# A change to a kernel

A Trainium2 kernel in Tile. Each change is traced through the code before it is run; then its result is given, and at the end why.

## The inputs

From the reference program:

~~~python
D_MODEL = 1024
BATCH = 1
SEQ = 256
DEPTH = 1
CHUNK = 64
CONV_DIM = D_MODEL
CONV_WIDTH = 31
GLA_HEADS = 4
GLA_DK = D_MODEL // 2
GLA_DV = D_MODEL
GLA_HK = GLA_DK // GLA_HEADS
GLA_HV = GLA_DV // GLA_HEADS
GATE_RANK = 16
GATE_TAU = 16.0
N_GROUPS = 8
EXPERTS_PER_GROUP = 8
N_EXPERTS = N_GROUPS * EXPERTS_PER_GROUP
TOP_K = 2
D_EXPERT = D_MODEL // 2
MOE_BLOCK = 128
LN_EPS = 1e-5
RMS_EPS = 1e-6
DEEPNORM_ALPHA = (2.0 * DEPTH) ** 0.25
DEEPNORM_BETA = (8.0 * DEPTH) ** -0.25
IN_SPLITS = (CONV_DIM, CONV_DIM, GLA_DK, GLA_DK, GLA_DV, GLA_DV, GATE_RANK, D_MODEL, D_MODEL)
D_IN_PROJ = sum(IN_SPLITS)
PLE_DIM = 256
EPS = 1e-6
LRU_WIDTH = 1024
LRU_BLOCKS = 8
LRU_BLOCK = LRU_WIDTH // LRU_BLOCKS
LRU_CONV = 4
LRU_C = 8.0
N_HEADS = 8
HEAD_DIM = 128
N_KV_HEADS = 2
GROUP = N_HEADS // N_KV_HEADS
ATTN_WIDTH = N_HEADS * HEAD_DIM
KV_WIDTH = N_KV_HEADS * HEAD_DIM
IDX_HEADS = 8
IDX_DIM = 64
TOPK_MAX = 256
Q_BLOCK = 128
N_BUCKETS = 32
MAX_DISTANCE = 128
D_FF = 3072
def setup_inputs(seed=0):
    out = dict(first_inputs(seed))
    for name, value in second_inputs(seed + 1).items():
        if name != "x":
            out[name + "_2"] = value
    return out
def setup_inputs(seed=0):
    import zlib
    import numpy as np
    out = dict(_drawn_inputs(seed))
    spreads = {}
    factors = {'b_in': 3.885,
     'conv_b': 3.681,
     'conv_ln_g': 2.86,
     'conv_ln_b': 5.34,
     'b_conv_out': 4.132,
     'b_gate_up': 3.554,
     'gla_norm_g': 3.708,
     'b_router_group': 6.873,
     'b_router_expert': 7.423,
     'lru_conv_b_2': 4.165,
     'lru_ba_2': 64.0,
     'lru_bx_2': 43.147,
     'q_norm_2': 8.0,
     'k_norm_2': 8.0,
     'ffn_conv_b_2': 8.0,
     'ple_norm_2': 7.568}
    for name, (base, spread) in spreads.items():
        noise = np.random.default_rng([zlib.crc32(name.encode()), seed]).standard_normal(out[name].shape)
        drawn = base * np.exp(spread * noise) if base else spread * noise
        out[name] = __import__('jax').numpy.asarray(drawn.astype(out[name].dtype))
    for name, factor in factors.items():
        out[name] = (out[name] * factor).astype(out[name].dtype)
    return out
~~~

## The kernel

This version passes the check below. Parts that the changes do not touch are left out, as marked.

~~~python
import math
from contextlib import ExitStack
import numpy as np
import concourse.bass as bass
import concourse.tile as tile
from concourse import mybir
F32 = mybir.dt.float32
F32R = mybir.dt.float32r
I32 = mybir.dt.int32
U32 = mybir.dt.uint32
AF = mybir.ActivationFunctionType
ALU = mybir.AluOpType
AX = mybir.AxisListType
PSUM = bass.MemoryType.PSUM
T = 256
D = 1024
P = 128
KC = D // P
NT = T // P
# ... lines 20 to 23 left out
N_EXP = 64
CAP = 32
N_BLK = 16
N_POS = 63
# ... lines 28 to 43 left out
VEC = {}
# ... lines 45 to 88 left out
def layout(inp):
# ... lines 90 to 100 left out
    parts = []
# ... lines 102 to 114 left out
    wm = np.empty((N_EXP, 6, P, 2, 1024), np.float32)
# ... lines 116 to 119 left out
    w2 = g["w_in_2"][0]
    lx, lg, qq, kk, vv, qi, ki, wi, ga, gb = np.split(w2, np.cumsum([1024, 1024, 1024, 256, 256, 512, 64, 8, 1024])[:9], axis=1)
    ga, lb = _wT(ga), _wT(g["w_lru_br_2"][0])
    parts = [_wT(lx), _wK(np.concatenate([kk, vv], 1)), _wT(qq), _wT(qi), _wT(lg),
# ... lines 124 to 131 left out
    wab = np.concatenate([g["lru_wa_2"][0], g["lru_wx_2"][0]], 0)
    out["wab"] = np.ascontiguousarray(wab.transpose(1, 0, 2)).reshape(P, 16 * P)
    pT = g["p_2"][0, 0].T.reshape(2, P, T).transpose(1, 0, 2).reshape(P, 2 * T)
    wp = g["w_ple_proj_2"][0].reshape(2, P, 2, 512).transpose(2, 1, 0, 3).reshape(2, P, D)
    out["wpp"] = np.ascontiguousarray(np.concatenate([wp, np.stack([pT, pT])], 2))
    out["rel"] = np.ascontiguousarray(g["rel_bias_2"])
    vec = {
# ... lines 139 to 144 left out
        "fconv_w": g["ffn_conv_w_2"][0], "fconv_b": g["ffn_conv_b_2"][0], "ln1_b": g["ln1_b"][0], "ln1_g": g["ln1_g"][0], "mix_norm": g["mix_norm_2"][0],
    }
    out["vec"] = np.ascontiguousarray(np.concatenate([_pcol(vec[n]) for n in VEC], 1))
    row = {
# ... lines 149 to 151 left out
        "ffn_norm": g["ffn_norm_2"][0], "ple_norm": g["ple_norm_2"][0],
# ... lines 153 to 157 left out
class Part:
    def __init__(self, ts, i):
        self.ts, self.i = ts, i
# ... lines 161 to 167 stand in the diff
def nop():
    pass
class Builder:
    def __init__(self, tc, I, ctx):
        self.tc, self.nc, self.I = tc, tc.nc, I
# ... lines 173 to 175 left out
        self.after, self.ready, self.held = None, [], []
# ... lines 177 to 180 left out
        self.ring = pool(name="ring", bufs=N_RING[0])
# ... lines 182 to 187 left out
        self.x1 = self.cpool.tile([P, NT, D], F32, tag="x1", name="x1")
        self.pa, self.pb = pool(name="pa", bufs=1), pool(name="pb", bufs=1)
        self.gain = self.cpool.tile([P, D], F32, tag="gain", name="gain")
    def nm(self, s):
        self.n += 1
        return f"{s}_{self.n}"
    def t(self, pool, shape, tag, dt=F32, bufs=None):
        kw = {} if bufs is None else {"bufs": bufs}
        return pool.tile(shape, dt, tag=tag, name=self.nm(tag), **kw)
    def ps(self):
        return self.t(self.psum, [P, 512], "ps")
    def v(self, name, i=0, n=1):
        o, _ = VEC[name]
        return self.vec[:, o + i:o + i + n]
    def c(self, name):
        o, n = CON[name]
        return self.con[:, o:o + n]
    def row(self, pool, name, tag=None, n=None, bufs=None):
        o, w = ROW[name]
        t = self.t(pool, [P, w], tag or name, bufs=bufs)
        self.nc.sync.dma_start(t, self.I["row"][0:1, o:o + w].to_broadcast([P, w]))
        return t
    def spread_row(self, t, name):
        nc = self.nc
        o, w = ROW[name]
        nc.scalar.dma_start(t[0:1, :], self.I["row"][0:1, o:o + w])
        def part(c):
            ps = self.ps()
# ... lines 216 to 225 stand in the diff
        self.nc.sync.dma_start(w, src)
        return w
    def next_w(self):
        self.wi += 1
        if self.ready:
            return self.ready.pop(0)
        return self.load(self.W[self.wi - 1])
    def pump(self, n=None):
        if n is None:
# ... lines 235 to 239 left out
        for _ in range(min(n, len(self.bg))):
            self.bg.pop(0)()
    def split(self, src, shape, pool, tag="hl"):
        nc = self.nc
        hi = self.t(pool, shape, tag + "h", F32R, bufs=3)
        lo = self.t(pool, shape, tag + "l", F32R, bufs=2)
        n = 2 if self.wi == 1 else 1
        lo_after, self.lo_after = self.lo_after, None
        def late(i):
            r = self.after[i] if self.after is not None else lo_after if i else None
            return self.tc.issue_after(r.ins) if r is not None else ExitStack()
        for i in range(n):
            ks = slice(i * shape[1] // n, (i + 1) * shape[1] // n)
            with late(0):
                nc.scalar.copy(hi[:, ks], src[:, ks])
            with late(1):
                nc.vector.tensor_tensor(lo[:, ks], src[:, ks], hi[:, ks].bitcast(F32), ALU.subtract)
        self.pump(self.npump)
        return hi, lo
    def weights(self, k):
        v = lambda a: a.rearrange("p (k c) -> p k c", k=k)
        if self.held:
            hi, lo = self.held.pop(0)
# ... lines 263 to 274 stand in the diff
    def proj_T(self, n, xh, xl, evac, j0=0):
        nc = self.nc
        for j in range(j0, j0 + n):
            whole = self.wi in self.whole
            fresh = bool(self.held)
            if not whole:
                hi, lo = self.weights(8)
            ps = self.ps().rearrange("p (m t) -> p m t", m=2)
            if whole:
                w = self.next_w().rearrange("p (k c) -> p k c", k=8)
                self.pump(self.npump)
                for m in range(2):
                    for k in range(8):
                        nc.tensor.matmul(ps[:, m, :], w[:, k, m * P:(m + 1) * P], self.xt[:, k, :], start=(k == 0), stop=(k == 7))
                    if m == 0:
                        self.pump(self.npump)
                evac(j, ps)
                continue
            for m in range(2):
                o = ps[:, m, :]
                ms = slice(m * P, (m + 1) * P)
                hh = [(hi, xh, k) for k in range(8)]
                hl = [(hi, xl, k) for k in range(8)]
                lh = [(lo, xh, k) for k in range(8)]
                seq = hh + lh + hl if fresh else [p for q in zip(hh, hl) for p in q] + lh
                for i, (w, y, k) in enumerate(seq):
                    nc.tensor.matmul(o, w[:, k, ms], y[:, k, :], start=(i == 0), stop=(i == 23))
# ... lines 302 to 313 stand in the diff
            for k in range(8):
                nc.tensor.matmul(ps, hi[:, k, ms], xh.both(k), start=(k == 0), stop=(k == 7), skip_group_check=True)
            o = ps[:, :T]
            for k in range(8):
                nc.tensor.matmul(o, lo[:, k, ms], xh[:, k, :], start=False, stop=(k == 7), skip_group_check=True)
            if m == 0:
                self.pump(self.npump)
            nc.scalar.copy(e[:, m, :], ps[:, T:])
            nc.vector.tensor_tensor(e[:, m, :], o, e[:, m, :], ALU.add)
        evac(j, e)
    def proj_tok(self, nk, xh, xl, evac, ahead=False):
        nc = self.nc
        pss = [self.ps() for _ in range(NT)]
        for kg in range(nk):
            hi, lo = self.weights(4)
            for t in range(NT):
                ts = slice(t * P, (t + 1) * P)
                for i in range(4):
                    k = 4 * kg + i
                    nc.tensor.matmul(pss[t], xh[:, k, ts], hi[:, i, :], start=(k == 0), stop=False)
                    nc.tensor.matmul(pss[t], xl[:, k, ts], hi[:, i, :], start=False, stop=False)
                for i in range(4):
                    k = 4 * kg + i
                    nc.tensor.matmul(pss[t], xh[:, k, ts], lo[:, i, :], start=False, stop=(k == 4 * nk - 1))
                if t == 0:
                    self.pump(self.npump)
                    if ahead and kg == nk - 1:
                        self.split_ahead()
# ... lines 342 to 348 left out
    def ln_stats(self, st, t, c, y):
        self.nc.vector.bn_stats(st[:, t, c, :], y)
    def norm_gain(self, st, t, y, out, g):
# ... lines 352 to 356 left out
        for c in range(2):
            cs = slice(c * 512, (c + 1) * 512)
            r = nc.vector.scalar_tensor_tensor(out[:, cs], y[c], mv[:, 0:1], g[:, cs], ALU.subtract, ALU.mult)
        return rs, r
    def norm_end(self, out, rs, b):
        for c in range(2):
            cs = slice(c * 512, (c + 1) * 512)
            self.nc.vector.scalar_tensor_tensor(out[:, cs], out[:, cs], rs, b[:, cs], ALU.mult, ALU.add)
    def setup(self):
        nc, I = self.nc, self.I
# ... lines 367 to 376 left out
        self.wsm = self.t(cp, [P, KC, 88], "wsm")
# ... lines 378 to 385 left out
    def block1(self):
        nc, I, tc = self.nc, self.I, self.tc
        self.W, self.wi = I["w1"], 0
        ident = self.c("ident")
        with ExitStack() as es:
            self.hl = es.enter_context(tc.tile_pool(name="hl1", bufs=3, side="right"))
            late = es.enter_context(tc.tile_pool(name="late", bufs=2, side="right"))
            front = es.enter_context(ExitStack())
            self.moe_ctx = ExitStack()
            s = self.s1 = self.moe_ctx.enter_context(tc.tile_pool(name="s1", bufs=5))
            self.g8 = self.moe_ctx.enter_context(tc.tile_pool(name="g8", bufs=4))
            g4 = front.enter_context(tc.tile_pool(name="g4", bufs=1))
            def s8(shape, dt=F32):
                return self.t(s, shape, "w", dt)
# ... lines 400 to 408 left out
            xh, xl = s8([P, KC, T], F32R), s8([P, KC, T], F32R)
# ... lines 410 to 458 left out
            acc = self.t(self.pa, [P, 8, T], "w")
# ... lines 460 to 468 left out
            pa = {}
            def ev_g(j, o):
                sg = e2([P, 2, T])
# ... lines 472 to 486 left out
            def ev_q(j, o):
# ... lines 488 to 500 left out
            for c in range(2):
                cs = slice(c * 512, (c + 1) * 512)
                self.proj_tok(2, xh, xl, lambda t, o: nc.vector.tensor_tensor(vt[:, t, cs], o, bv[:, cs], ALU.add))
            oh, ol = self.t(late, [P, 8, T], "m", F32R), self.t(late, [P, 8, T], "m", F32R)
            states, pso, rso = [], {}, {}
            def state(t, hp):
                if hp == 0:
                    states.extend([q4([P, 4, 256]) for _ in range(2)])
                pss = [self.ps() for _ in range(2)]
# ... lines 510 to 515 left out
                for b in range(2):
                    n = 2 * t + b
                    st, ps = states[n], pss[b]
# ... lines 519 to 541 left out
            def outT(t, hp):
                og = e2([P, 512])
                for i in range(2):
                    nc.scalar.activation(og[:, i * 256:(i + 1) * 256], pso[t, hp][:, i * 256:(i + 1) * 256], AF.Copy,
                                         scale=rso[t][:, 2 * hp + i:2 * hp + i + 1])
# ... lines 547 to 549 left out
                fs, ts = slice(4 * hp, 4 * hp + 4), slice(t * P, (t + 1) * P)
# ... lines 551 to 553 left out
            st = lambda t, hp: (lambda: state(t, hp))
            ot = lambda t: [lambda: outT(t, 0), lambda: outT(t, 1)]
            self.fg += [st(0, 0), st(0, 1), nop, lambda: outs(0), st(1, 0), *ot(0), st(1, 1), nop, lambda: outs(1), nop, *ot(1)]
            def gate(b0):
                sg = [q4([P, 4, T]) for _ in range(2)]
# ... lines 559 to 565 left out
            sgb = gate(8)
# ... lines 567 to 602 left out
            st = self.t(self.small, [P, NT, 2, 6], "bst", bufs=1)
# ... lines 604 to 628 left out
            def xT(c, t):
                ps = self.ps()
                ts = slice(t * P, (t + 1) * P)
# ... lines 632 to 697 left out
                nc.vector.tensor_scalar(diag[:, t, :], self.c("ident"), rs, None, ALU.mult)
# ... lines 699 to 713 left out
    def route(self, q, sel, ind):
        nc = self.nc
        ident = self.c("ident")
# ... lines 717 to 733 left out
        last = lambda a: a.rearrange("p (t o) -> p t o", o=1).to_broadcast(B8)
        io8 = self.c("iota")[:, 0:8].rearrange("p (o e) -> p o e", o=1).to_broadcast(B8)
        gl = lg[:, :, 0:8]
        gm, oh, im = sm([P, NT]), sm(B8), sm([P, NT])
# ... lines 738 to 760 left out
        ps = self.ps()
# ... lines 762 to 789 left out
    def residual(self, ln):
        nc = self.nc
        g, y = ln[:, 0:D], ln[:, D:2 * D]
        def part(t):
            nc.vector.scalar_tensor_tensor(y, self.x1[:, t, :], ALPHA, g, ALU.mult, ALU.mult)
            for c in range(2):
                nc.tensor.matmul(self.acc[t][c], self.c("ident"), y[:, c * 512:(c + 1) * 512], start=False, stop=True,
                                 skip_group_check=True)
        return [lambda t=t: part(t) for t in range(NT)]
    def gather(self, G, xg, ne, e0=0):
        nc = self.nc
        cs, n = slice(e0 * CAP, ne * CAP), (ne - e0) * CAP
        def part(k):
            ps = self.ps()
            for t in range(NT):
                nc.tensor.matmul(ps[:, :n], self.x1[:, t, k * P:(k + 1) * P], G[:, t, cs], start=(t == 0), stop=(t == NT - 1))
            if k % 2:
                nc.scalar.activation(xg[:, k, cs], ps[:, :n], AF.Identity, bias=self.v("ln1_b", k), scale=self.v("ln1_g", k))
            else:
                nc.vector.tensor_scalar(xg[:, k, cs], ps[:, :n], self.v("ln1_g", k), self.v("ln1_b", k), ALU.mult, ALU.add)
        return [lambda k=k: part(k) for k in range(KC)]
    def expert(self, wts, xg, c0, ys, r0, q, fill=None, rest=None, pre=()):
        nc = self.nc
        fill = list(fill or [])
# ... lines 814 to 820 left out
        pa = self.ps()
# ... lines 822 to 835 left out
            nc.tensor.transpose(pt[:, i * 64:(i + 1) * 64], h[:, i * P:(i + 1) * P], self.c("ident")[0:64, 0:64])
# ... lines 837 to 851 left out
    def combine(self, WT, ys, rows=P):
        def part(c, t):
            self.nc.tensor.matmul(self.acc[t][c], WT[:rows, t * P:(t + 1) * P], ys[:rows, c * 512:(c + 1) * 512],
                                  start=False, stop=True, skip_group_check=True)
        return [lambda c=c, t=t: part(c, t) for c in range(2) for t in range(NT)]
    def moe(self):
        nc, tc = self.nc, self.tc
        wm = self.I["wm"]
        with ExitStack() as es:
# ... lines 861 to 869 left out
            rk, wt = self.rk, self.wt
# ... lines 871 to 875 left out
            def load(src):
                if self.early:
                    return self.early.pop(0)
                pool = turn[self.nl % len(turn)]
                self.nl += 1
                if pool is self.pa and e >= 59:
                    pool = ring3
                if pool is ring3:
                    i = RING3[n3[0] % N_RING[2]]
                    n3[0] += 1
                    w = first.pop(i) if i in first else self.t(ring3, [P, 2048], f"w{i}", bufs=1)
                    nc.sync.dma_start(w, src)
                    return w
                return load(src) if pool is self.pb and self.rb is not None else self.load(src, pool)
            self.rb = None
            for g in range(16):
                ne = min(4, N_POS - 4 * g)
# ... lines 893 to 904 left out
                if g < 15:
                    WT, ys = self.t(s, [P, T], "WT"), self.t(s, [P, D], "ys")
                else:
                    w = self.t(self.s1, [P, 2048], "w")
                    WT, ys = w[:, D:D + T], w[:, 0:D]
                def slot_weights():
                    for t in range(NT):
                        nc.vector.tensor_tensor(W[:, t, ns].rearrange("p (e c) -> p e c", c=CAP), Gv[t], ex(wt[:, t, gs]), ALU.mult)
                    ps = self.ps()
                    for t in range(NT):
                        nc.tensor.transpose(ps[ns, t * P:(t + 1) * P], W[:, t, ns], self.c("ident"))
                    nc.scalar.copy(WT[ns], ps[ns, :T])
# ... lines 917 to 920 left out
                for i in range(ne):
                    e = 4 * g + i
                    if e < Z_MIN:
                        wts = [load(wm[e, j]) for j in range(6)]
                    else:
                        x = bass.ds(nc.sync.value_load(order[0:1, e:e + 1], min_val=Z_MIN, max_val=N_EXP - 1), 1)
                        wts = [load(wm[x, j].rearrange("o p c -> (o p) c")) for j in range(6)]
                    if e == 59:
                        lgb = self.t(self.pa, [P, 2048], "w")
                        lg, lb = lgb[:, 0:D], lgb[:, D:]
                        rows = self.spread_row(lg, "ln2_g") + self.spread_row(lb, "ln2_b")
                    if e == 61:
                        for f in rows:
                            f()
                    fill = rest = None
                    if e == N_POS - 1:
                        fill, comb = self.combine(*late), self.combine(WT, ys, ne * CAP)
                        rest = comb[0]
                    r = self.expert(wts, xg, i * CAP, ys, i * CAP, q, fill, rest, pre if e == 0 else ())
                    if e == 0:
                        slot_weights()
                    if e == 1:
                        order = self.leave_out(cnt, rk, wt, self.t(s, [P, NT, 4 * CAP], "W"), self.t(s, [P, NT, 4 * CAP], "G"))
                        tabs = self.moe_rest_tables(cnt, s)
                        order = self.order_int(cnt, order)
                    if e == 9:
                        ln1 = self.t(self.s1, [P, 2048], "w")
                        ln1_row = self.spread_row(ln1[:, 0:D], "ln1_g")
# ... lines 949 to 956 left out
                late = WT, ys
                if g != 14:
                    with tc.issue_after(r.ins):
                        for f in comb[1:] if g == 15 else self.combine(WT, ys):
                            f()
            st = self.t(self.small, [P, NT, 2, 6], "bst", bufs=1)
# ... lines 963 to 982 stand in the diff
        iota = self.c("iota")
        w, v = w.rearrange("p t c -> p (t c)"), v.rearrange("p t c -> p (t c)")
        sh, ns, tmp = w[:, 0:64], w[:, 64:128], w[:, 128:256].rearrange("p (t e) -> p t e", t=NT)
# ... lines 986 to 997 left out
        for a, n in ((rk, NT), (wt, NT), (one(cnt), 1)):
# ... lines 999 to 1012 left out
    def moe_rest_tables(self, cnt, s):
        nc = self.nc
        f = lambda tag: self.t(s, [P, 64], tag, bufs=1)
        st, en = f("nbs"), f("nbe")
        w = self.t(s, [P, NT, 4 * CAP], "W")
        nb, tmp = w[:, 0, 0:64], w[:, 1, 0:64]
        nc.vector.tensor_scalar(nb, cnt, float(CAP), None, ALU.is_gt)
        for m in range(2, T // CAP):
            nc.vector.tensor_scalar(tmp, cnt, float(CAP * m), None, ALU.is_gt)
# ... lines 1022 to 1024 left out
        nc.vector.tensor_tensor_scan(en, self.ones[:, 0:64], nb, 0.0, ALU.mult, ALU.add)
        nc.vector.tensor_tensor(st, en, nb, ALU.subtract)
        tot = self.t(s, [P, 1], "ntot", I32, bufs=1)
        nc.vector.tensor_copy(tot, en[:, 63:64])
        jc = self.t(s, [P, 1], "jc", bufs=1)
        nc.vector.memset(jc, 0.0)
        return st, en, tot, jc
    def moe_rest(self, tabs, rk, wt, s, q, lst):
        nc, tc = self.nc, self.tc
        st, en, tot, jc = tabs
        iota = self.c("iota")
        total = nc.values_load(tot[0:1, 0:1], min_val=0, max_val=N_BLK)
        with tc.If(total > 0):
            with tc.For_i(0, total, 1):
                S = self.t(s, [P, 64], "rS", bufs=1)
                a = self.t(s, [P, 64], "ra", bufs=1)
                nc.vector.tensor_scalar(S, st, jc, None, ALU.is_le)
# ... lines 1042 to 1049 left out
                nc.vector.tensor_scalar(a, st, jc, -1.0, ALU.subtract, ALU.mult)
                nc.vector.scalar_tensor_tensor(a, a, 1.0, S, ALU.add, ALU.mult)
                nc.vector.tensor_reduce(ef[:, 1:2], a, AX.X, ALU.add)
                nc.vector.tensor_scalar(ef[:, 1:2], ef[:, 1:2], S[:, 63:64], float(CAP), ALU.subtract, ALU.mult)
                G = self.t(s, [P, NT, CAP], "rG", bufs=1)
                Wr = self.t(s, [P, NT, CAP], "rW", bufs=1)
                rw = self.t(s, [P, NT, 2], "rrw", bufs=1)
                for t in range(NT):
                    for i, src in enumerate((rk, wt)):
                        nc.vector.tensor_tensor(a, S, src[:, t, :], ALU.mult)
                        nc.vector.tensor_reduce(rw[:, t, i:i + 1], a, AX.X, ALU.add)
                    nc.vector.tensor_tensor(rw[:, t, 0:1], rw[:, t, 0:1], ef[:, 1:2], ALU.subtract)
                    nc.vector.tensor_scalar(G[:, t, :], iota[:, 1:CAP + 1], rw[:, t, 0:1], None, ALU.is_equal)
# ... lines 1063 to 1069 stand in the diff
                xg = tail[:, D + T:D + 2 * T].rearrange("p (k c) -> p k c", k=KC)
                for f in self.gather(G, xg, 1):
                    f()
                ps = self.ps()
                for t in range(NT):
                    nc.tensor.transpose(ps[0:CAP, t * P:(t + 1) * P], Wr[:, t, :], self.c("ident"))
                nc.vector.tensor_copy(WT[0:CAP, :], ps[0:CAP, :T])
                self.expert(wts, xg, 0, ys, 0, q)
                for f in self.combine(WT, ys, CAP):
                    f()
                for c in range(2):
                    for t in range(NT):
                        self.ln_stats(lst, t, c, self.acc[t][c])
    def early_bias(self, j0, n, rel):
        nc = self.nc
        o, _ = CON["buck"]
        ps = self.ps()
        for i in range(n):
            j = j0 + i
# ... lines 1089 to 1091 left out
    def sq_half(self, ss, t, c):
        return self.nc.scalar.activation(self.ps(), self.x1[:, t, c * 512:(c + 1) * 512], AF.Square, scale=D ** -0.5, accum_out=ss[:, t, c:c + 1])
    def rms_scale(self, ss, t):
        nc = self.nc
        m, rs = self.t(self.small, [P, 1], "rms"), self.t(self.small, [P, 1], "rrs")
        nc.vector.tensor_scalar(m, ss[:, t, 0:1], ss[:, t, 1:2], RMS_EPS, ALU.add, ALU.add)
        nc.gpsimd.tensor_tensor(rs, m, self.mhalf[:, :1], ALU.pow)
# ... lines 1099 to 1105 stand in the diff
        rs = self.rms_scale(ss, t)
        xs = self.t(q, [P, D], "q", bufs=self.nq)
        for b in range(2):
            bs = slice(b * 512, (b + 1) * 512)
            nc.vector.scalar_tensor_tensor(xs[:, bs], self.x1[:, t, bs], rs, self.gain[:, bs], ALU.mult, ALU.mult)
            ps = self.ps()
            for i in range(4):
                f = 4 * b + i
                nc.tensor.transpose(ps[:, i * P:(i + 1) * P], xs[:, f * P:(f + 1) * P], self.c("ident"))
            ks, ts = slice(4 * b, 4 * b + 4), slice(t * P, (t + 1) * P)
            r = self.split_psum(hi[:, ks, ts], lo[:, ks, ts], ps.rearrange("p (i t) -> p i t", i=4))
        return r[1]
    def rms_cols(self, dgs, hi, lo, name):
        nc = self.nc
        pss = [self.ps().rearrange("p (i t) -> p i t", i=2) for _ in range(4)]
        for t in range(NT):
            for k in range(KC):
                nc.tensor.matmul(pss[k // 2][:, k % 2, t * P:(t + 1) * P], self.x1[:, t, k * P:(k + 1) * P], dgs[t], start=True, stop=True)
        for k in range(KC):
            ps, g = pss[k // 2][:, k % 2, :], self.v(name, k)
            r = (nc.scalar.activation(hi[:, k, :], ps, AF.Copy, scale=g),
                 nc.vector.scalar_tensor_tensor(lo[:, k, :], ps, g, hi[:, k, :].bitcast(F32), ALU.mult, ALU.subtract))
        return r
# ... lines 1129 to 1133 left out
        nc.scalar.activation(e, a, AF.Exp, scale=-1.0)
# ... lines 1135 to 1145 left out
    def ple(self, c):
        nc = self.nc
        w = self.t(self.ring, [P, 2048], "w")
        nc.sync.dma_start(w[:, 0:1536], self.I["wpp"][c])
        def part(t):
            ps = self.ps()
            for k in range(2):
                nc.tensor.matmul(ps, w[:, D + k * T + t * P:D + k * T + (t + 1) * P], w[:, k * 512:(k + 1) * 512],
                                 start=(k == 0), stop=(k == 1))
            return ps
        return part
    def block2(self, out, dgs):
        nc, I, tc = self.nc, self.I, self.tc
        self.W, self.wi, self.whole = I["w2"], 0, ()
        x = self.x1
        ident = self.c("ident")
        def q4(shape, dt=F32):
            return self.t(qp, shape, "q", dt)
        with ExitStack() as es:
            self.hl = es.enter_context(tc.tile_pool(name="hl2", bufs=3))
            s = es.enter_context(tc.tile_pool(name="s2", bufs=6))
            inner = es.enter_context(ExitStack())
            qp = inner.enter_context(tc.tile_pool(name="q2", bufs=7))
            self.nq = 7
            def s8(shape, dt=F32):
                return self.t(s, shape, "s", dt)
            c8 = self.t(self.small, [P, 8], "c8", bufs=1)
            self.softplus_neg(c8, self.v("lam", 0, 8))
# ... lines 1174 to 1187 stand in the diff
                self.after = None
                ua, r, ii = lr[m // 4]
                i = m % 4
                ps = self.ps()
                nc.tensor.matmul(ps[:, 0:T], wab[:, m, :], ua[:, i, :], start=True, stop=True)
                nc.tensor.matmul(ps[:, T:2 * T], wab[:, 8 + m, :], ua[:, i, :], start=True, stop=True)
                nc.scalar.activation(r[:, i, :], ps[:, 0:T], AF.Sigmoid, bias=self.v("ba", m))
                nc.scalar.activation(ii[:, i, :], ps[:, T:2 * T], AF.Sigmoid, bias=self.v("bx", m))
            def tanhs(g):
                ua, r, ii = lr[g]
                nc.vector.tensor_tensor(ii, ii, ua, ALU.mult)
                for i in range(4):
                    nc.scalar.activation(ua[:, i, :], r[:, i, :], AF.Tanh, scale=c8[:, 4 * g + i:4 * g + i + 1])
            def exps(g):
                ua, r, ii = lr[g]
                for i in range(4):
                    nc.scalar.activation(r[:, i, :], r[:, i, :], AF.Exp, scale=nc8[:, 4 * g + i:4 * g + i + 1])
# ... lines 1205 to 1233 left out
            kv = self.t(at, [P, NT, 512], "kv")
            self.proj_tok(2, xh, xl, lambda t, o: nc.scalar.copy(kv[:, t, :], o))
            vv = kv[:, :, 256:512]
            kT = self.t(at, [P, 2, T], "kT")
            gk = self.t(self.small, [P, 1], "gk")
            nc.vector.tensor_tensor(gk, self.v("q_norm"), self.v("k_norm"), ALU.mult)
            def knorm():
                for t in range(NT):
                    ss = self.t(self.small, [P, 2], "kss")
                    rs = self.t(self.small, [P, 2], "krs")
                    for h in range(2):
                        e = self.t(at, [P, T], "rl", bufs=2)[:, :P]
                        nc.scalar.activation(e, kv[:, t, h * P:(h + 1) * P], AF.Square, accum_out=ss[:, h:h + 1])
                    self.rpow(rs, ss, 1.0 / P, RMS_EPS)
                    for h in range(2):
                        nc.vector.tensor_scalar(kv[:, t, h * P:(h + 1) * P], kv[:, t, h * P:(h + 1) * P], rs[:, h:h + 1], None, ALU.mult)
            def ktrans():
                psk = self.ps()
                for t in range(NT):
                    for h in range(2):
                        nc.tensor.transpose(psk[:, h * T + t * P:h * T + (t + 1) * P], kv[:, t, h * P:(h + 1) * P], ident)
                nc.scalar.mul(kT, psk.rearrange("p (h t) -> p h t", h=2), gk)
            bg(knorm)
# ... lines 1257 to 1263 stand in the diff
                    for m in range(2):
# ... lines 1265 to 1271 stand in the diff
                    self.rpow(rq[:, t, :], pss[t][:, 0:8], 1.0 / P, RMS_EPS)
# ... lines 1273 to 1279 stand in the diff
            kiT = self.t(at, [P, T], "kiT")
            ps = self.ps()
            for k in range(KC):
                nc.tensor.matmul(ps[0:72, :T], wsh[:, k, :], xh[:, k, :], start=(k == 0), stop=False)
                nc.tensor.matmul(ps[0:72, :T], wsh[:, k, :], xl[:, k, :], start=False, stop=False)
                nc.tensor.matmul(ps[0:72, :T], wsl[:, k, :], xh[:, k, :], start=False, stop=(k == KC - 1))
            wiT = self.t(at, [P, 2, T], "qs", bufs=2)[:, 0, :]
            nc.scalar.copy(wiT[64:72, :], ps[64:72, :T])
            for r in (0, 64):
                nc.scalar.copy(kiT[r:r + 64, :], ps[0:64, :T])
            wis = self.t(at, [P, NT, 8], "wis")
            def wiswap():
                ps = self.ps()
                for t in range(NT):
                    nc.tensor.transpose(ps[:, t * 8:(t + 1) * 8], wiT[64:72, t * P:(t + 1) * P], ident[64:72, 64:72])
                nc.vector.tensor_scalar(wis, ps[:, :16].rearrange("p (t h) -> p t h", t=NT), 8.0 ** -0.5, None, ALU.mult)
            cz = self.c("causal")
            nm = self.t(at, [P, P], "nm")
            nc.vector.tensor_scalar(nm, cz, 1.0, 3.0e38, ALU.subtract, ALU.mult)
            neg = [self.t(at, [P, T], "sc%d" % t) for t in range(NT)]
            pair = []
            def score(t, h):
                n, sc = (t + 1) * P, neg[t]
                if h % 2 == 0:
                    pair.extend([self.ps(), self.ps()])
                    for i in range(2):
                        r0 = i * 64
                        nc.tensor.matmul(pair[i][:, :n], qiT[r0:r0 + 64, h // 2, t * P:(t + 1) * P], kiT[r0:r0 + 64, :n],
# ... lines 1308 to 1352 left out
            def probT(t, h):
                L = Ls.pop((t, h))
                pt = self.ps()
                for b in range(t + 1):
                    nc.tensor.transpose(pt[:, b * P:(b + 1) * P], L[:, b * P:(b + 1) * P], ident)
                if t == 0:
                    nc.scalar.copy(PT0[:, h, :], pt[:, :P])
                else:
                    nc.scalar.copy(PT1[:, :, h, :], pt[:, :2 * P].rearrange("p (b t) -> p b t", b=2))
# ... lines 1362 to 1373 left out
                seq += [sm[0][i], sm[1][i - LAG]]
            self.bg += seq + sm[1][16 - LAG:]
            self.npump = 3
# ... lines 1377 to 1401 stand in the diff
                    ps = self.ps()
                    v4 = ps.rearrange("p (h t) -> p h t", h=4)
                    if t == 0:
# ... lines 1405 to 1408 left out
                    self.split_psum(oh[:, hs, t * P:(t + 1) * P], ol[:, hs, t * P:(t + 1) * P], v4)
            mh, ml = s8([P, 8, T], F32R), s8([P, 8, T], F32R)
            def ev_b(j, o):
                m = slice(2 * j, 2 * j + 2)
                sv = sgb[j // 2][:, 2 * (j % 2):2 * (j % 2) + 2, :]
                nc.vector.scalar_tensor_tensor(sv, sv, 1.0, o, ALU.add, ALU.mult)
# ... lines 1415 to 1445 stand in the diff
            self.nq = 4
            self.cat = es.enter_context(tc.tile_pool(name="cat", bufs=3))
            fw = VEC["fconv_w"][0]
            hh, hl = [], []
            for i in range(12):
                gt = q4([P, 2, T])
                if i % 4 == 0:
                    pl, tg = (s, "s") if i < 8 else (sf, "sf")
                    hh.append(self.t(pl, [P, 8, T], tg, F32R))
                    hl.append(self.t(pl, [P, 8, T], tg, F32R))
                def ev_fg(j, o):
                    for i in range(2):
                        m = 2 * j + i
                        a = gt[:, i, :]
                        for k in (2, 1, 0):
                            wk = self.vec[:, fw + 3 * m + k:fw + 3 * m + k + 1]
                            d = 2 - k
                            if d == 0:
                                nc.scalar.activation(a, o[:, i, :], AF.Identity, bias=self.v("fconv_b", m), scale=wk)
# ... lines 1465 to 1467 left out
                def ev_fu(j, o):
# ... lines 1469 to 1471 left out
                    nc.scalar.copy(h, gt)
                    nc.vector.tensor_tensor(l, gt, h.bitcast(F32), ALU.subtract)
                self.proj_cat(i, xh, xl, ev_fg)
                self.proj_cat(i, xh, xl, ev_fu)
            class Cat:
                def __init__(self, ts):
                    self.ts = ts
                def __getitem__(self, i):
                    return self.ts[i[1] // 8][:, i[1] % 8, i[2]]
            ss = self.t(self.small, [P, NT, 2], "rss")
            for c in range(2):
                self.proj_tok(6, Cat(hh), Cat(hl), lambda t, o: ev_o(c, t, o, 1.0), ahead=c == 1)
            xh, xl = ple_norm(1)
            for c in range(2):
                cs = slice(c * 512, (c + 1) * 512)
# ... lines 1487 to 1493 stand in the diff
def kernel(**inputs):
    import concourse.bacc as bacc
    from concourse.bass_utils import run_bass_kernel_spmd
    nc = bacc.Bacc("TRN2", target_bir_lowering=False, num_devices=1)
    lay = layout(inputs)
    arrays, I = {}, {}
    for name, a in lay.items():
        arrays[f"in_{name}_dram"] = a
        I[name] = nc.dram_tensor(f"in_{name}_dram", a.shape, mybir.dt.from_np(a.dtype), kind="ExternalInput").ap()
    out = nc.dram_tensor("out_0_dram", (1, T, D), F32, kind="ExternalOutput").ap()
    with tile.TileContext(nc) as tc, ExitStack() as ctx:
        b = Builder(tc, I, ctx)
        b.setup()
        b.block1()
        ss = b.moe()
        b.block2(out[0], ss)
    r = run_bass_kernel_spmd(nc, [arrays], core_ids=[0])
    return r.results[0]["out_0_dram"]
~~~

## The check

Each version is built for the chip and then run in the instruction-level simulator with its race detector on. The run must end, and the outputs must be finite and agree with the reference within bounds. A version can fail by a data race, a semaphore race, a deadlock, NaN or inf, wrong values, a read of memory that it has not written, or a refusal by the build. The simulator fills memory that was never written with NaN and refuses most reads of bytes that still belong to an earlier tile. Tile gives a tile its slot at its first write; tiles of one tag take their slots in the order in which the code first writes them, while other ready work may be reordered; a deadlock over slots is found when the kernel is built.

## Change 1, to the kernel above

~~~diff
--- before.py
+++ after.py
@@ -161,7 +161,8 @@
     def __getitem__(self, at):
         p, k, t = at
         if isinstance(k, slice):
-            return self.ts[k.start // 4][p, :, self.i, t]
+            a = k.start % 4
+            return self.ts[k.start // 4][p, a:a + k.stop - k.start, self.i, t]
         return self.ts[k // 4][p, k % 4, self.i, t]
     def both(self, k):
         return self.ts[k // 4][:, k % 4].rearrange("p i t -> p (i t)")
@@ -216,10 +217,8 @@
             nc.tensor.matmul(ps, self.ones[0:1, :], t[0:1, c:c + 512], start=True, stop=True)
             nc.scalar.copy(t[:, c:c + 512], ps)
         return [lambda c=c: part(c) for c in range(0, w, 512)]
-    def load_gain(self, name, place=None):
+    def load_gain(self, name):
         o, w = ROW[name]
-        if place is not None:
-            self.gain = place
         self.nc.sync.dma_start(self.gain, self.I["row"][0:1, o:o + w].to_broadcast([P, w]))
     def load(self, src, pool=None):
         w = self.t(pool or self.ring, [P, 2048], "w")
@@ -263,12 +262,11 @@
             self.pump(self.npump)
             return v(hi), v(lo)
         return self.split(v(self.next_w()), [P, k, 2048 // k], self.hl)
-    def split_ahead(self, after=None):
+    def split_ahead(self):
         w = self.next_w()
         hi, lo = self.t(self.hl, [P, 2048], "hlh", F32R, bufs=3), self.t(self.hl, [P, 2048], "hll", F32R, bufs=2)
         self.nc.scalar.copy(hi, w)
-        with self.tc.issue_after(after.ins) if after is not None else ExitStack():
-            self.nc.vector.tensor_tensor(lo, w, hi.bitcast(F32), ALU.subtract)
+        self.nc.vector.tensor_tensor(lo, w, hi.bitcast(F32), ALU.subtract)
         self.held.append((hi, lo))
     def split_psum(self, hi, lo, ps):
         return self.nc.scalar.copy(hi, ps), self.nc.vector.tensor_tensor(lo, ps, hi.bitcast(F32), ALU.subtract)
@@ -302,12 +300,12 @@
                 if m == 0:
                     self.pump(self.npump)
             evac(j, ps)
-    def proj_cat(self, j, xh, xl, evac):
+    def proj_cat(self, j, xh, xl, evac, e=None):
         nc = self.nc
         if self.held:
             return self.proj_T(1, xh, xl, evac, j)
         hi, lo = self.weights(8)
-        e = self.t(self.cat, [P, 2, T], "e")
+        e = self.t(self.cat, [P, 2, T], "e") if e is None else e
         for m in range(2):
             ps = self.ps()
             ms = slice(m * P, (m + 1) * P)
@@ -963,20 +961,14 @@
             for c in range(2):
                 for t in range(NT):
                     self.ln_stats(st, t, c, self.acc[t][c])
-            part = self.ple(0)
-            self.wab = self.load(self.I["wab"])
-            self.ready += [self.load(self.I["w2"][j]) for j in range(2)]
-            pss = [part(0)]
             self.moe_rest(tabs, rk, wt, s, q, st)
-            pss.append(part(1))
-            self.pp0 = self.gain.rearrange("p (t c) -> p t c", t=NT)
             ss, dgs = self.t(self.small, [P, NT, 2], "rss"), []
             for t in range(NT):
-                nc.scalar.copy(self.pp0[:, t, :], pss[t])
                 self.norm_end(self.x1[:, t, :], self.norm_gain(st, t, self.acc[t], self.x1[:, t, :], lg)[0], lb)
                 for c in range(2):
                     last = self.sq_half(ss, t, c)
                 dgs.append(self.rms_diag(ss, t))
+            self.after = last, None
             return dgs
     def leave_out(self, cnt, rk, wt, w, v):
         nc = self.nc
@@ -1063,7 +1055,7 @@
                     nc.vector.tensor_scalar(Wr[:, t, :], G[:, t, :], rw[:, t, 1:2], None, ALU.mult)
                 nc.vector.tensor_scalar(jc, jc, 1.0, None, ALU.add)
                 e = nc.sync.value_load(ei[0:1, 0:1], min_val=0, max_val=N_EXP - 1)
-                wts = [self.load(self.I["wm"][bass.ds(e, 1), j].rearrange("o p c -> (o p) c"), self.s1 if j < 2 else self.g8)
+                wts = [self.load(self.I["wm"][bass.ds(e, 1), j].rearrange("o p c -> (o p) c"), self.s1 if j < 2 else self.ring)
                        for j in range(6)]
                 tail = self.t(self.s1, [P, 2048], "w")
                 ys, WT = tail[:, 0:D], tail[:, D:D + T]
@@ -1099,7 +1091,7 @@
         return rs
     def rms_diag(self, ss, t):
         dg = self.c("buck")[:, t * P:(t + 1) * P]
-        self.dg_end = self.nc.vector.tensor_scalar(dg, self.c("ident"), self.rms_scale(ss, t), None, ALU.mult)
+        self.nc.vector.tensor_scalar(dg, self.c("ident"), self.rms_scale(ss, t), None, ALU.mult)
         return dg
     def rms_T(self, ss, q, hi, lo, t):
         nc = self.nc
@@ -1174,14 +1166,17 @@
             nc8 = self.t(self.small, [P, 8], "nc8", bufs=1)
             nc.vector.tensor_scalar(nc8, c8, -8.0, None, ALU.mult)
             nc.vector.tensor_scalar(c8, c8, 8.0, None, ALU.mult)
-            wab = self.wab.rearrange("p (n d) -> p n d", n=16)
-            self.split_ahead(self.dg_end)
-            xh, xl = s8([P, KC, T], F32R), s8([P, KC, T], F32R)
-            self.after = self.rms_cols(dgs, xh, xl, "mix_norm")
+            wab = self.load(I["wab"]).rearrange("p (n d) -> p n d", n=16)
+            def parts():
+                ts = [s8([P, 4, 2, T], F32R) for _ in range(2)]
+                return Part(ts, 0), Part(ts, 1)
+            xh, xl = parts()
+            self.after = self.after[0], self.rms_cols(dgs, xh, xl, "mix_norm")[1]
+            self.load_gain("ffn_norm")
             at = inner.enter_context(tc.tile_pool(name="at", bufs=1))
             bg = self.bg.append
             self.npump = 1
-            yh, yl = s8([P, 8, T], F32R), s8([P, 8, T], F32R)
+            yh, yl = parts()
             cw = VEC["lconv_w"][0]
             lr = []
             def gates(m):
@@ -1257,7 +1252,6 @@
             qT = self.t(self.pa, [P, 8, T], "w")
             pss = [self.ps() for _ in range(NT)]
             def ev_q(j, o):
-                nc.vector.tensor_copy(qT[:, 2 * j:2 * j + 2, :], o)
                 e = self.t(at, [P, 2, T], "qs", bufs=2)
                 nc.scalar.activation(e, o, AF.Square)
                 def sums():
@@ -1265,7 +1259,8 @@
                         for t in range(NT):
                             nc.tensor.matmul(pss[t][:, 2 * j + m:2 * j + m + 1], e[:, m, t * P:(t + 1) * P], self.ones[:, 0:1], start=True, stop=True)
                 self.fg += [nop, sums]
-            self.proj_T(4, xh, xl, ev_q)
+            for j in range(4):
+                self.proj_cat(j, xh, xl, ev_q, qT[:, 2 * j:2 * j + 2, :])
             rq = self.t(at, [P, NT, 8], "rq")
             def qnorm():
                 for t in range(NT):
@@ -1273,7 +1268,8 @@
                 nc.vector.tensor_scalar(rq, rq, 128.0 ** -0.5, None, ALU.mult)
             self.fg.append(qnorm)
             qiT = q4([P, 4, T])
-            self.proj_T(2, xh, xl, lambda j, o: nc.scalar.copy(qiT[:, 2 * j:2 * j + 2, :], o))
+            for j in range(2):
+                self.proj_cat(j, xh, xl, lambda j, o: None, qiT[:, 2 * j:2 * j + 2, :])
             wsm2 = self.t(self.ring, [P, KC, 72], "w")
             nc.sync.dma_start(wsm2, I["wsm2"].rearrange("p (k c) -> p k c", k=KC))
             wsh, wsl = self.split(wsm2, [P, KC, 72], self.hl)
@@ -1377,25 +1373,28 @@
             def ev_l(j, o):
                 i = slice(2 * (j % 2), 2 * (j % 2) + 2)
                 js = slice(2 * j, 2 * j + 2)
-                gl = self.t(at, [P, 2, T], "qs", bufs=2)
+                gl = o
                 nc.scalar.activation(gl, o, AF.Gelu_apprx_tanh)
                 nc.vector.tensor_tensor(gl, gl, lr[j // 2][0][:, i, :], ALU.mult)
                 nc.scalar.copy(yh[:, js, :], gl)
                 nc.vector.tensor_tensor(yl[:, js, :], gl, yh[:, js, :].bitcast(F32), ALU.subtract)
-            self.proj_T(4, xh, xl, ev_l)
+            for j in range(4):
+                self.proj_cat(j, xh, xl, ev_l, self.t(at, [P, 2, T], "qs", bufs=2))
             self.npump = 2
             m1 = s8([P, 8, T])
             for g in range(2):
                 sg = q4([P, 4, T])
-                self.proj_T(2, xh, xl, lambda j, o: nc.scalar.activation(
-                    sg[:, 2 * (j % 2):2 * (j % 2) + 2, :], o, AF.Tanh, scale=0.5), 2 * g)
-                self.proj_T(2, yh, yl, lambda j, o: nc.vector.scalar_tensor_tensor(
-                    m1[:, 2 * j:2 * j + 2, :], sg[:, 2 * (j % 2):2 * (j % 2) + 2, :], 1.0, o, ALU.add, ALU.mult), 2 * g)
+                for j in range(2):
+                    self.proj_cat(j, xh, xl, lambda j, o: nc.scalar.activation(o, o, AF.Tanh, scale=0.5), sg[:, 2 * j:2 * j + 2, :])
+                for j in range(2 * g, 2 * g + 2):
+                    self.proj_cat(j, yh, yl, lambda j, o: nc.vector.scalar_tensor_tensor(
+                        o, sg[:, 2 * (j % 2):2 * (j % 2) + 2, :], 1.0, o, ALU.add, ALU.mult), m1[:, 2 * j:2 * j + 2, :])
             sgb = [q4([P, 4, T]) for _ in range(2)]
-            self.proj_T(4, xh, xl, lambda j, o: nc.scalar.activation(
-                sgb[j // 2][:, 2 * (j % 2):2 * (j % 2) + 2, :], o, AF.Tanh, scale=0.5))
+            for j in range(4):
+                self.proj_cat(j, xh, xl, lambda j, o: nc.scalar.activation(o, o, AF.Tanh, scale=0.5),
+                              sgb[j // 2][:, 2 * (j % 2):2 * (j % 2) + 2, :])
             self.pump()
-            oh, ol = s8([P, 8, T], F32R), s8([P, 8, T], F32R)
+            oh, ol = parts()
             for h in range(2):
                 hs = slice(4 * h, 4 * h + 4)
                 for t in range(NT):
@@ -1415,31 +1414,30 @@
                 nc.vector.tensor_tensor(m1[:, m, :], m1[:, m, :], sv, ALU.add)
                 nc.scalar.copy(mh[:, m, :], m1[:, m, :])
                 nc.vector.tensor_tensor(ml[:, m, :], m1[:, m, :], mh[:, m, :].bitcast(F32), ALU.subtract)
-            self.proj_T(4, oh, ol, ev_b)
+            e = self.wsm.rearrange("p k c -> p (k c)")[:, 0:2 * T].rearrange("p (m t) -> p m t", m=2)
+            for j in range(4):
+                self.proj_cat(j, oh, ol, ev_b, e)
             def ev_o(c, t, o, f):
                 cs = slice(c * 512, (c + 1) * 512)
                 xc = x[:, t, cs]
                 nc.vector.scalar_tensor_tensor(xc, o, f, xc, ALU.mult, ALU.add)
                 self.sq_half(ss, t, c)
             ss = self.t(self.small, [P, NT, 2], "rss")
-            self.load_gain("ffn_norm", self.t(at, [P, NT, 512], "kv").rearrange("p t c -> p (t c)"))
             for c in range(2):
                 self.proj_tok(2, mh, ml, lambda t, o: ev_o(c, t, o, 0.5), ahead=c == 1)
-            ppb = self.t(self.pa, [P, 2 * D], "w")
-            pp = [self.pp0, ppb[:, 0:D].rearrange("p (t c) -> p t c", t=NT)]
+            pp = self.t(self.pa, [P, NT, D], "w")
             def ple_norm(c):
                 ts = [s8([P, 4, 2, T], F32R) for _ in range(2)]
                 hi, lo = Part(ts, 0), Part(ts, 1)
-                part, pss = self.ple(1) if c else None, []
+                part, pss = self.ple(c), []
                 for t in range(NT):
-                    if c:
-                        pss.append(part(t))
+                    pss.append(part(t))
                     self.lo_after = self.rms_T(ss, qp, hi, lo, t)
-                for t, ps in enumerate(pss):
-                    nc.scalar.copy(pp[1][:, t, :], ps)
+                for t in range(NT):
+                    nc.scalar.copy(pp[:, t, c * 512:(c + 1) * 512], pss[t])
                 return hi, lo
             xh, xl = ple_norm(0)
-            self.load_gain("ple_norm", ppb[:, D:])
+            self.load_gain("ple_norm")
             inner.close()
             qp = es.enter_context(tc.tile_pool(name="q3", bufs=4))
             sf = es.enter_context(tc.tile_pool(name="sf", bufs=2))
@@ -1487,7 +1485,7 @@
                 def ev_p(t, o):
                     e = self.t(qp, [P, 512], "q", bufs=4)
                     nc.scalar.activation(e, o, AF.Sigmoid)
-                    nc.vector.tensor_tensor(e, e, pp[c][:, t, :], ALU.mult)
+                    nc.vector.tensor_tensor(e, e, pp[:, t, cs], ALU.mult)
                     nc.vector.tensor_tensor(e, e, x[:, t, cs], ALU.add)
                     nc.sync.dma_start(out[t * P:(t + 1) * P, cs], e)
                 self.proj_tok(2, xh, xl, ev_p)
~~~

### Trace

**Step 1, the diff in order.**
- `Part.__getitem__`: a slice now yields `a:a + k.stop - k.start` with `a = k.start % 4`.
- `load_gain` loses `place`, so it always targets `self.gain` (cpool, [P,1024]).
- `split_ahead` loses `after`.
- `proj_cat` gains a destination `e`.
- `moe`: the early `ple(0)`, `wab`, two ready weights, and `pp0` go; `self.after = last, None` is added.
- `moe_rest`: weights 2..5 move from `g8` to `ring`, tag "w".
- `rms_diag`: `dg_end` goes.
- `block2`: `wab` loads into the ring; `xh/xl`, `yh/yl`, `oh/ol` become `Part` pairs; an early gain load is added.
- q, qi, l, the gates and b use `proj_cat`, with destinations `qT`, `qiT`, "qs" tiles, `sg`, `m1`, `sgb` and a view of `wsm`.
- `ev_o`/`ple_norm`: `pp` is one pa tile [P,2,1024], with `ple(c)` for both c.

**Step 2, Part indices.** `js` runs 0:2, 2:4, 4:6, 6:8. For 0:2, ts[0], a=0; for 2:4, ts[0], 2:4; for 4:6, ts[1], 0:2; for 6:8, ts[1], 2:4. `hs` 0:4 and 4:8 give a=0 and 0:4 of each tile. Old uses in `rms_T` are 4 wide, hence unchanged. `rms_cols` uses integer k, which takes the last return line. `both(k)` gives `[P, 2*256]`, hi then lo, one 512-column bank.

**Step 3, arithmetic of `proj_cat`.** The bank gets hi·xh in columns 0..255 and hi·xl in 256..511, `start` at k=0. Then `lo`·xh adds into `ps[:, :T]` with `start=False`, over bits already set by the first matmuls; the Trainium skill's PSUM page says a matmul without the first flag accumulates where the bit is set. The copy of `ps[:,T:]` plus `o` is the three-term sum `proj_T` made. The vector add has one PSUM input and one SBUF input, which is legal.

**Step 4, can `held` divert a call so that `e` stays unwritten?** With `if self.held`, `proj_T` is used and `e` ignored; for `qiT` the evac is `None`, so that would leave its slice unwritten. `held` is filled only by `split_ahead`. The one at block2's start is removed; the printed calls are `ahead=c == 1` in the mh loop and in the FFN output loop, both after every new `e=` caller. The first entry goes to `proj_cat(0, ..., ev_fg)`, which has no `e` and evacuates from `o`; the second to the first `ev_p` projection. A leftover from block1 would already have mispaired weights with block2's own queue in the starting version. Closed.

**Step 5, weight order.** `wi=0`, and `ready` is no longer filled, so `next_w` loads W[0], W[1], in turn. Loop counts: q 4, qi 2, l 4, then per g two xh and two yh, then 4, then 4; the same counts and interleaving as before. For g=1 the yh calls use j=2,3: `m1[:,4:6]`, `[6:8]`, sg halves 0 and 1. Right. sg's xh calls use j=0,1, destinations 0:2 and 2:4.

**Step 6, `self.after`.** `last` is a ScalarE activation; `rms_cols(...)[1]` a VectorE instruction. `late(0)` wraps the scalar copy, `late(1)` the vector subtract, so engines match. At wi==1, n=2: halves of 8, 0:4 and 4:8. Neither predecessor needs the weights, so no cycle appears. The tuple with `None` is replaced before a `split`, and `late` tests `r is not None` anyway. `gates` sets it to `None`.

**Step 7, moe_rest ring.** Per trip: two weights plus `tail` in s1 (5 slots), four weights in ring. `N_RING[0]` is left out. The ring previously held ple, wab and two weights across the loop; these are gone, so nothing pins a ring slot across it. Earlier expert weights have been read by then. Loads are waited for by Tile as for g8.

**Step 8, `wab`.** It takes a ring slot before W[0], as it did before W[0] earlier. `gates` is its printed reader, and the name `wab` is bound before it.

**Step 9, slots of tag "s" (6).** x0, x1, y0, y1, PT1 and m1 make six; o0 and o1 take slots freed by y (last read in g=1) or x (last read in sgb). Tile counts match the old pairs.

**Step 10, PSUM around pumps.** `proj_cat` pumps in `weights` and at m==0, as `proj_T` does, and one `ps` is live at the second pump. At m==1 a new bank is taken after the first can drain. The held `pss` pair of the q phase is unchanged.

**Step 11, "qs" and in-place evacs.** In `ev_l` the tile passed is [P,2,256] from two slots, first written after the m==0 pump, so no background "qs" use falls inside. `gl = o` is activated in place; fine. `ev_q` reads `qT` slices, now written by `proj_cat` itself; its own `e` is a local.

**Step 12, does `wsm` still carry something?** It is [P,8,88] = 704 columns; the view takes 512. Loading is in left-out setup lines; its readers are unseen, but block2 loads `wsm2` separately into a ring tile. It is an ordinary pool tile, so earlier reads are tracked and `e` waits. Reuse over four j: `ev_b` reads `o` into `sv`, then the next write waits on that read. Merely slower.

**Step 13, gain.** "ffn_norm" is loaded once; `rms_T` in `ple_norm(0)` reads it; then "ple_norm" overwrites after those tracked reads, and `ple_norm(1)` reads that. `pp0` no longer aliases the gain, so no clobber. No printed reader of `pp0` or `dg_end` remains.

**Step 14, `pp`.** pa has one "w" slot: lgb, then qT, then pp, each first written after the previous one's last reads (scores precede mh). `ple_norm(c)` writes columns c·512 for t=0,1; `ev_p` reads `pp[:, t, cs]`, the same bytes. The ple tile reads columns up to 1536, exactly what was loaded. The c=0 call repeats the c=1 PSUM pattern: two held banks plus rotating ones. No new tag grows SBUF.

**Step 15, weighing.** No fault was found. The riskiest new access is the unwritten-destination path with `e` under `held`, closed by `held` being empty until the mh loop's `ahead`. Next is the `wsm` reuse, closed by tracked accesses and by `wsm2` being separate. The residue is the left-out lines that use `xh` and the ring size. The forecast is that the version passes.

Verdict before the run: it passes the check (chance of passing: 87 in 100).

### Result

The version passed the check.

## Why change 1 passed

A near version deadlocked:

~~~text
DeadlockException: Deadlock detected!
Tile w_1433_10481 (needed by I-10426, BassTileConditionalBlock from kernel.py::1039) is waiting for a slot of tag 'w' of pool 'g8' (bufs=4); only 3 of that tag's slots are held (by w_1420_10400, w_1421_10402, w_1422_10404), but this control-flow block can't start until as many are free as its body uses.
If the tiles on a line above must be live at the same time, raise bufs= for their tag or give some of them another tag.
  line 1510, in kernel: with tile.TileContext(nc) as tc, ExitStack() as ctx:
~~~

From that version to this one (the hunks that bear on the fault; 10 others are left out):

~~~diff
--- before.py
+++ after.py
@@ -935,9 +932,6 @@
                             f()
                     fill = rest = None
-                    if e == N_POS - 2:
-                        fill = self.combine(*late)
                     if e == N_POS - 1:
-                        self.moe_rest(tabs, rk, wt, s, q)
-                        comb = self.combine(WT, ys, ne * CAP)
+                        fill, comb = self.combine(*late), self.combine(WT, ys, ne * CAP)
                         rest = comb[0]
                     r = self.expert(wts, xg, i * CAP, ys, i * CAP, q, fill, rest, pre if e == 0 else ())
@@ -965,19 +959,15 @@
                             f()
             st = self.t(self.small, [P, NT, 2, 6], "bst", bufs=1)
-            for t in range(NT):
-                for c in range(2):
+            for c in range(2):
+                for t in range(NT):
                     self.ln_stats(st, t, c, self.acc[t][c])
-            part = self.ple(0)
-            self.wab = self.load(self.I["wab"])
-            self.ready += [self.load(self.I["w2"][j]) for j in range(2)]
-            pss = [part(0), part(1)]
-            self.pp0 = self.gain.rearrange("p (t c) -> p t c", t=NT)
+            self.moe_rest(tabs, rk, wt, s, q, st)
             ss, dgs = self.t(self.small, [P, NT, 2], "rss"), []
             for t in range(NT):
-                nc.scalar.copy(self.pp0[:, t, :], pss[t])
                 self.norm_end(self.x1[:, t, :], self.norm_gain(st, t, self.acc[t], self.x1[:, t, :], lg)[0], lb)
                 for c in range(2):
                     last = self.sq_half(ss, t, c)
                 dgs.append(self.rms_diag(ss, t))
+            self.after = last, None
             return dgs
     def leave_out(self, cnt, rk, wt, w, v):
@@ -1066,7 +1056,7 @@
                 nc.vector.tensor_scalar(jc, jc, 1.0, None, ALU.add)
                 e = nc.sync.value_load(ei[0:1, 0:1], min_val=0, max_val=N_EXP - 1)
-                wts = [self.load(self.I["wm"][bass.ds(e, 1), j].rearrange("o p c -> (o p) c"), self.g8 if j < 2 else self.ring)
+                wts = [self.load(self.I["wm"][bass.ds(e, 1), j].rearrange("o p c -> (o p) c"), self.s1 if j < 2 else self.ring)
                        for j in range(6)]
-                tail = self.t(self.g8, [P, 2048], "w")
+                tail = self.t(self.s1, [P, 2048], "w")
                 ys, WT = tail[:, 0:D], tail[:, D:D + T]
                 xg = tail[:, D + T:D + 2 * T].rearrange("p (k c) -> p k c", k=KC)
~~~

The easiest place to break is the conditional block in `moe_rest`. The near run states the rule in its message: the block "can't start until as many are free as its body uses". There the body took three `g8` slots (two weights and `tail`) out of 4. It was called at `if e == N_POS - 1:`, after `wts` had been loaded and before `self.expert(wts, ...)`. Three `g8` slots were held, so one was free. The holders are likely weights of that last expert, whose reads come after the block in the code; `turn` is left out, so this pairing is not shown by a run.

In this version `self.moe_rest(tabs, rk, wt, s, q, st)` stands after every `self.expert` and the last `comb` calls, so those weights are released before the block. The body takes no `g8` slot: `self.s1 if j < 2 else self.ring` and `tail` in `s1` make three of five `s1` slots and four `ring` slots. The kernel before the change also passed with the call after the experts, so its four `g8` slots could free.

Change 1 also removes `self.ple(0)`, `self.wab` and the two `self.ready` loads ahead of the block, so none of these four `ring` tiles is held across it. `N_RING[0]` is not printed.

On a chip. No chip run of this version is shown, and a pass in the simulator leaves that open.

The trace in hindsight. Step 7 decided it: expert weights "have been read by then" and nothing "pins a ring slot across it". It did not state that, as the message puts it, this control-flow block can't start until as many of that tag's slots are free as its body uses, and did not count other `s1` holders. Step 15 ranked the unwritten destination under `held` highest, which is sound but not where the near version broke. The recount agrees: 704 and 512 columns of `wsm`, 1536 of the `ple` tile, four ring loads. Step 7 rested on the left-out `N_RING[0]`, and step 12 on unseen `wsm` readers. The pass settles both doubts for the checker.

To carry over. When a conditional block's tiles move to other pools, count its slots per tag against the tiles still live where it is called, including weights loaded before it but read after it.
